# A change to a kernel

A Trainium2 kernel in raw Bass. Each change is traced through the code before it is run; then its result is given, and at the end why.

## The inputs

From the reference program:

~~~python
D_MODEL = 1024
BATCH = 1
SEQ = 256
DEPTH = 1
GRID_W = 64
CTX_LEN = 256
HEAD_DIM = 64
ROPE_THETA = 10000.0
NORM_EPS = 1e-6
Q_BLOCK = 128
DIFF_HEADS = 4
DIFF_V_DIM = 2 * HEAD_DIM
DIFF_WIDTH = DIFF_HEADS * DIFF_V_DIM
GQA_Q_HEADS = 8
GQA_KV_HEADS = 2
GQA_GROUP = GQA_Q_HEADS // GQA_KV_HEADS
GQA_WIDTH = GQA_Q_HEADS * HEAD_DIM
MIX_WIDTH = DIFF_WIDTH + GQA_WIDTH
GQA_KV_WIDTH = GQA_KV_HEADS * HEAD_DIM
IN_COLS = 3 * DIFF_WIDTH + GQA_WIDTH + 2 * GQA_KV_WIDTH
_IN_SPLITS = (DIFF_WIDTH, 2 * DIFF_WIDTH, 3 * DIFF_WIDTH,
              3 * DIFF_WIDTH + GQA_WIDTH, 3 * DIFF_WIDTH + GQA_WIDTH + GQA_KV_WIDTH)
PEER_HEADS = 8
PEER_N_KEYS = 128
PEER_N_EXPERTS = PEER_N_KEYS * PEER_N_KEYS
PEER_QUERY_DIM = 256
PEER_HALF = PEER_QUERY_DIM // 2
PEER_TOPK = 16
PEER_CHUNK = 128
DEPTH_2 = 2
MIX_WIDTH_2 = D_MODEL
FOURIER_WIDTH = MIX_WIDTH_2 // 2
N_HEADS = (MIX_WIDTH_2 - FOURIER_WIDTH) // HEAD_DIM
N_KV_HEADS = 2
KV_GROUP = N_HEADS // N_KV_HEADS
BLOCK = 128
def setup_inputs(seed=0):
    out = dict(first_inputs(seed))
    for name, value in second_inputs(seed + 1).items():
        if name != "x":
            out[name + "_2"] = value
    return out
def setup_inputs(seed=0):
    import zlib
    import numpy as np
    out = dict(_drawn_inputs(seed))
    spreads = {}
    factors = {'norm1_g': 8.0,
     'norm2_g': 8.0,
     'diff_lq1': 8.0,
     'diff_lq2': 3.224,
     'diff_subln_g': 7.713,
     'gqa_q_norm_g': 8.0,
     'gqa_k_norm_g': 8.0,
     'peer_wq': 3.511,
     'peer_subkeys': 3.488,
     'peer_u': 3.946,
     'peer_v': 3.521,
     'norm1_2': 3.694,
     'b_fourier_2': 3.774,
     'q_norm_2': 8.0,
     'k_norm_2': 8.0,
     'sink_2': 8.0,
     'g_fourier_out_2': 6.167,
     'g_attn_out_2': 5.327,
     'norm2_2': 5.524,
     'conv_b_2': 5.462}
    for name, (base, spread) in spreads.items():
        noise = np.random.default_rng([zlib.crc32(name.encode()), seed]).standard_normal(out[name].shape)
        drawn = base * np.exp(spread * noise) if base else spread * noise
        out[name] = __import__('jax').numpy.asarray(drawn.astype(out[name].dtype))
    for name, factor in factors.items():
        out[name] = (out[name] * factor).astype(out[name].dtype)
    return out
~~~

## The kernel

This version passes the check below. Parts that the changes do not touch are left out, as marked.

~~~python
from contextlib import ExitStack
import numpy as np
import concourse.bass as bass
from concourse import mybir
F32 = mybir.dt.float32
F32R = mybir.dt.float32r
U32 = mybir.dt.uint32
ALU = mybir.AluOpType
ACT = mybir.ActivationFunctionType
AX = mybir.AxisListType
P = 128
D = 1024
S = 256
NC = S // P
KD = D // P
EPS = 1e-6
HD = 64
# ... lines 18 to 23 left out
NKEY = 128
LAYERS = 2
# ... lines 26 to 31 stand in the diff
MOD_A = 4
MODA_ORDER = (0, 2, 1, 3)
# ... lines 34 to 43 left out
IP = sum(IN_PIECES)
def in_end(b):
# ... lines 46 to 55 stand in the diff
    + [(7 + UP + j, min(4, FT - 4 * j)) for j in range(DOWN)]
WO_AT = [(5 + n, 2 * half + q) for half in range(2) for n in range(2) for q in range(2)]
# ... lines 58 to 62 left out
P_O, P_UP, P_DOWN = slot_end(2), slot_end(6), slot_end(6 + UP)
assert slot_end(5) == P_O + 6
# ... lines 65 to 71 stand in the diff
STAGES = NC * PH
# ... lines 73 to 79 stand in the diff
    for name, w in widths.items():
        out[name] = (at, w)
# ... lines 82 to 89 left out
TB = 4
# ... lines 91 to 98 left out
        self.eng, self.sem, self.passed, self.base, self.n = eng, sem, passed, 0, 0
    def run(self, ins, settle=False):
        ins.then_inc(self.sem, 1)
        self.n += 1
        self.eng.wait_ge(self.sem, self.base + self.n)
        if settle:
            self.eng.sem_inc(self.passed, 1)
    def enter(self, var, per):
        self.start, self.per = self.base + self.n, per
# ... lines 108 to 111 left out
def program(nc, x, ctx, const, lpar, b1w, wq, sk, uv, lw, out):
    with ExitStack() as stack:
        def sb(name, shape, dt=F32):
            return stack.enter_context(nc.sbuf_tensor(name, shape, dt))
        def sem(name):
            return stack.enter_context(nc.semaphore(name))
        ring = sb("ring", [P, RING, SLOT])
        with nc.sbuf_tensor("arena", [P, 82 * 256], F32) as arena, nc.sbuf_tensor("hT", [P, KD, S], F32) as hT, \
                nc.sbuf_tensor("skb", [P, 2 * PH * NKEY], F32) as skb, nc.sbuf_tensor("wqb", [P, KD, 256], F32) as wqb:
            pass
        arena_r = sb("arena_r", [P, 82 * 256], F32R)
# ... lines 123 to 131 left out
        sm = sb("sm", [P, 512])
        ids = sb("ids", [P, 2, TOPK], U32)
# ... lines 134 to 139 stand in the diff
            a = of[:, kb * 256:kb * 256 + n]
            if len(shape) == 2:
                return a.rearrange("p (a b) -> p a b", a=shape[0])
            if len(shape) == 3:
                return a.rearrange("p (a b c) -> p a b c", a=shape[0], b=shape[1])
            return a
        def con(name):
            at, w = CO[name]
            return cst[:, at:at + w]
        def lpv(name):
            at, w = LO[name]
            return lp[:, at:at + w]
# ... lines 152 to 202 left out
        urow = area(8, NC, FW)
        qraw2 = area(12, NC, 512)
        kraw2 = area(16, NC, 128)
        qrow2 = area(17, NC, 512)
        krow2 = area(21, NC, 128)
        vrow2 = area(22, NC, 128)
        sqq2 = area(23, NC, 512)
# ... lines 210 to 220 stand in the diff
        hL = area(44, KD, S, of=arena_r)
        actH = area(0, FT, S, of=arena_r)
        actL = area(22, FT, S, of=arena_r)
        conv = area(52, 2, 2, S)
# ... lines 225 to 231 stand in the diff
        sil2 = small(8, 4)
        modc = small(48, 2)
# ... lines 234 to 240 left out
        rstd = small(32)
# ... lines 242 to 265 left out
        rope_t2 = [area(53, 512), area(55, 512)]
# ... lines 267 to 276 left out
        tile_done, tile_act, tile_dve = sem("tile_done"), sem("tile_act"), sem("tile_dve")
# ... lines 278 to 299 left out
        w_hi, w_lo, piece_used = sem("w_hi"), sem("w_lo"), sem("piece_used")
        stile_done, hi_out, lo_out = sem("stile_done"), sem("hi_out"), sem("lo_out")
        mix_tile, mix_hi, mix_lo = sem("mix_tile"), sem("mix_hi"), sem("mix_lo")
        act_prod, act_hi = sem("act_prod"), sem("act_hi")
        l_sc, l_masked, l_mx, l_exp, l_pt, l_pto, l_pv, l_pvo = (sem(n) for n in (
            "l_sc", "l_masked", "l_mx", "l_exp", "l_pt", "l_pto", "l_pv", "l_pvo"))
# ... lines 306 to 311 stand in the diff
            return ring[:, n % RING, :].rearrange("p (k n) -> p k n", k=KD)
        def lslot(j):
            return ring[:, (B1_SLOTS + j) % RING, :]
        def wait_slot(eng, n):
            eng.wait_ge(slot_in[n % RING], 16 * (n // RING + 1))
        def wait_lslot(eng, l, j):
            n = B1_SLOTS + j
            eng.wait_ge(slot_in[n % RING], l * (16 * LSLOTS // RING) + 16 * (n // RING + 1))
# ... lines 320 to 323 left out
        def transposes(pe, g0, tiles, off=0, base=0):
# ... lines 325 to 384 left out
        def row_tiles(rows, n=NC):
# ... lines 386 to 411 left out
        def out_high(act, *pieces):
            for p in pieces:
# ... lines 414 to 417 left out
                nc.scalar.activation(wHo[p % PIECES], out_raw(p), ACT.Copy).then_inc(wo_hi, 1)
# ... lines 419 to 424 left out
            return [[(hT[:, k, :], 0, 256, sc2[:, k:k + 1], modc[:, 24 + k, 0:1])] for k in range(KD)]
        def ops_lqk():
# ... lines 427 to 433 stand in the diff
        def weight_high(act, l, *pieces):
            for p in pieces:
                j, q = PIECE_AT[p]
                if q == 0:
                    wait_lslot(act, l, j)
                if p >= PIECES:
                    act.wait_ge(piece_used, l * PL + p - PIECES + 1)
                if P_O <= p < P_UP:
                    for kk in range(2):
                        cols_, k = slice(kk * 512, (kk + 1) * 512), 2 * q + kk
                        last = nc.scalar.activation(wH[p % PIECES][:, cols_], piece_raw(p)[:, cols_], ACT.Copy,
                                                    scale=lpv("gmix")[:, k:k + 1])
                    last.then_inc(w_hi, 1)
                    continue
                nc.scalar.activation(wH[p % PIECES], piece_raw(p), ACT.Copy).then_inc(w_hi, 1)
        def weight_rest(dve, l, *pieces):
            for p in pieces:
                dve.wait_ge(w_hi, l * PL + p + 1)
                if P_O <= p < P_UP:
                    for kk in range(2):
                        cols_, k = slice(kk * 512, (kk + 1) * 512), 2 * PIECE_AT[p][1] + kk
                        last = nc.vector.scalar_tensor_tensor(wL[p % PIECES][:, cols_], piece_raw(p)[:, cols_],
                                                              lpv("gmix")[:, k:k + 1],
                                                              wH[p % PIECES][:, cols_].bitcast(F32),
                                                              ALU.mult, ALU.subtract)
                    last.then_inc(w_lo, 1)
                    continue
                nc.vector.tensor_tensor(wL[p % PIECES], piece_raw(p), wH[p % PIECES].bitcast(F32), ALU.subtract)\
                    .then_inc(w_lo, 1)
# ... lines 463 to 471 left out
        def mix_part(dst, i):
            half, c, bank = MIX_TILES[i]
            return dst[:, 4 * half:4 * half + 4, c * P:(c + 1) * P], ps[:, bank, :].rearrange("p (k n) -> p k n", k=4)
        def mix_high(act, l, i):
            dst, src = mix_part(mixH, i)
            act.wait_ge(mix_tile, l * 4 + i + 1)
            nc.scalar.activation(dst, src, ACT.Copy).then_inc(mix_hi, 1)
        def mix_rest(dve, l, i):
            dst, src = mix_part(mixL, i)
            dve.wait_ge(mix_hi, l * 4 + i + 1)
            nc.vector.tensor_tensor(dst, src, mix_part(mixH, i)[0].bitcast(F32), ALU.subtract).then_inc(mix_lo, 1)
# ... lines 483 to 502 left out
        def heads_norm1(dve, V, run, variance, newton, rotate, cos1, sin1, rt, piece):
# ... lines 504 to 509 left out
            for raw, r0, nh, gain in ((gqraw, 0, 16, "gqn"), (gkraw, 16, 8, "gkn")):
                r3 = raw.rearrange("p c (h d) -> p (c h) d", d=HD)
# ... lines 512 to 526 left out
        def _(sp):
            head = CO["lam"][0]
            sp.dma_start(cst[:, 0:head], const[:, 0:head]).then_inc(const_in, 16)
            def b1_used(n):
                if n < MOD_A:
                    sp.wait_ge(a_raw, n + 1)
                    sp.wait_ge(a_lo, 2 * (n + 1))
                elif n in IN_SLOT:
                    sp.wait_ge(in_lo, in_end(IN_SLOT.index(n)))
                elif n in MODB_SLOT:
                    sp.wait_ge(mod_sum, KD * (MODB_SLOT.index(n) + 1))
                else:
# ... lines 539 to 552 stand in the diff
            for n in range(B1_SLOTS):
                if n >= RING:
                    b1_used(n - RING)
                w = 2048 if n == IN_SLOT[1] else SLOT
                sp.dma_start(ring[:, n % RING, 0:w], b1w[n, :, 0:w]).then_inc(slot_in[n % RING], 16)
                if n == 1:
                    sp.dma_start(ctxr, ctx.rearrange("(c p) d -> p c d", p=P)).then_inc(ctx_in, 16)
                    sp.dma_start(xr[:, :, :], x.rearrange("(c p) d -> p c d", p=P)).then_inc(x_in, 16)
                if n == MOD_A + 1:
                    sp.dma_start(cst[:, head:CW], const[:, head:CW]).then_inc(const2_in, 16)
            sp.dma_start(lps[:, :, :], lpar.rearrange("l p n -> p l n")).then_inc(lpar_in, 16)
            sp.wait_ge(modcol_done, MOD_A + MOD_B)
            sp.dma_start(wqb[:, :, :], wq[0, :, :].rearrange("p (k n) -> p k n", k=KD)).then_inc(wq_in, 16)
            sp.wait_ge(in_used, IP)
# ... lines 567 to 617 left out
        def _(pe):
# ... lines 619 to 863 left out
            with pe.Fori(0, LAYERS) as l:
# ... lines 865 to 868 left out
                def group(bank, w, lhs, rhs, n):
                    for k in range(n):
                        last = nc.tensor.matmul(ps[:, bank, 0:w], lhs(k), rhs(k), start=(k == 0), stop=(k == n - 1))
                    return last
                def split_tiles(g0, rows):
                    for k in range(KD):
                        g = g0 + k
                        if g % KD >= TB:
                            pe.wait_ge(lo_out, l * S_TILES + g - TB + 1)
                        for c in range(NC):
# ... lines 879 to 892 stand in the diff
                        if g0 is not None:
                            pe.wait_ge(lo_out, l * S_TILES + g0 + (q + 1) * kp)
                        products(p0 + q, [
# ... lines 896 to 905 left out
                for f in range(4):
# ... lines 907 to 948 stand in the diff
                def lvalues(m):
                    pe.wait_ge(l_pto, l * 8 + m + 1)
                    if m >= 1:
                        pe.wait_ge(l_pvo, l * 8 + m)
                    for g in range(2):
                        for kc in range(NC):
                            last = nc.tensor.matmul(ps[:, 4, g * HD:(g + 1) * HD],
                                                    PT2[:, m % 2, (2 * g + kc) * P:(2 * g + kc + 1) * P],
                                                    vrow2[:, kc, g * HD:(g + 1) * HD], start=(kc == 0), stop=(kc == 1))
                    last.then_inc(l_pv, 1)
                def turned(m):
                    pe.wait_ge(l_exp, l * 8 + m + 1)
                    if m >= 2:
                        pe.wait_ge(l_pto, l * 8 + m - 1)
                    for g in range(2):
                        for kc in range(NC):
                            at = (2 * g + kc) * P
                            last = nc.tensor.transpose(ps[:, 6 + m % 2, at:at + P], E2[:, m % 2, at:at + P], ident)
                    last.then_inc(l_pt, 1)
                def mix_tiles(i):
# ... lines 969 to 1019 stand in the diff
                    if ft >= 2:
                        pe.wait_ge(up_conv, l * 2 * FT + 2 * (ft - 2) + 2)
                    for t in range(2):
# ... lines 1023 to 1025 left out
                        for k in range(KD):
                            if ft == 0 and t == 0:
                                pe.wait_ge(lo_out, l * S_TILES + S_NORM2 + max(k + 1, TB + 1))
# ... lines 1029 to 1042 left out
        def _(act):
            chain = Chain(act, act_step, passed)
# ... lines 1045 to 1211 left out
            with act.Fori(0, LAYERS) as l:
# ... lines 1213 to 1223 left out
                for b in range(3):
# ... lines 1225 to 1227 left out
                    for c in range(NC):
                        src = ps[:, 4 + (2 * b + c) % 4, :]
                        if b == 0:
                            nc.scalar.activation(qraw2[:, c, :], src, ACT.Copy).then_inc(lproj_out, 1)
                        elif b == 1:
                            nc.scalar.activation(kraw2[:, c, :], src[:, 0:128], ACT.Copy)
                            nc.scalar.activation(vrow2[:, c, :], src[:, 128:256], ACT.Copy).then_inc(lproj_out, 1)
                        else:
                            nc.scalar.activation(urow[:, c, :], src, ACT.Copy).then_inc(lproj_out, 1)
                    if b == 1:
                        act.wait_ge(lproj_out, l * 6 + 4)
                        nc.scalar.activation(sqk2, kraw2, ACT.Square)
                        nc.scalar.activation(sqq2, qraw2, ACT.Square).then_inc(sq_done, 1)
                        weight_high(act, l, 8, 9)
                        roots(20, l * 4 + 7)
                        table(ACT.Exp)
# ... lines 1244 to 1251 stand in the diff
                        act.wait_ge(l_pt, l * 8 + m - 1)
                    for g in range(2):
                        nc.scalar.activation(E2[:, m % 2, g * S:(g + 1) * S], S2[:, m % 2, g * S:(g + 1) * S], ACT.Exp,
                                             bias=nmx[:, m % 2, g:g + 1], accum_out=zs[:, m % 2, g:g + 1])
# ... lines 1256 to 1284 stand in the diff
                roots(2, l * 4 + 9)
                table(ACT.Silu)
                tiles_high(act, l, S_NORM2, hH, lpv("n2"))
                weight_high(act, l, P_UP + 2)
                cv = lpv("conv").rearrange("p (f n) -> p f n", n=8)
                def gate(ft):
                    act.wait_ge(up_conv, l * 2 * FT + 2 * ft + 2)
                    if ft >= 2:
                        act.wait_ge(act_ready, l * FT + ft - 1)
                    nc.scalar.activation(sig[:, ft % 2, :], conv[:, ft % 2, 0, :], ACT.Silu).then_inc(silu_done, 1)
                def act_high(ft):
                    act.wait_ge(act_prod, l * FT + ft + 1)
                    nc.scalar.activation(actH[:, ft, :], sig[:, ft % 2, :], ACT.Copy).then_inc(act_hi, 1)
# ... lines 1298 to 1317 left out
        def _(dve):
            chain = Chain(dve, dve_step, passed)
# ... lines 1320 to 1330 left out
            def rotate(dst, src, cos, sin, nh, parts, t):
                half = HD // parts // 2
# ... lines 1333 to 1343 left out
                else:
                    s3 = src.rearrange("p (h s d) -> p h s d", s=2, d=half)
# ... lines 1346 to 1558 left out
            def products(n, c, ends=ENDS):
                for g, end in enumerate(ends):
                    start = ends[g - 1] if g else 0
                    for k in range(start, end):
                        dve.wait_ge(pair_in[k], 16 * n + 16)
                        V.tensor_tensor_reduce(out=urows[k], in0=urows[k], in1=hrow[:, c, :],
                                               scale=1.0, scalar=0.0, op0=ALU.mult, op1=ALU.add,
                                               accum_out=dots[:, c, k:k + 1]).then_inc(dots_ready, 1)
                        if k == start and g > 0:
                            weights(n, c, g - 1, ends)
                    if g == 0:
                        dve.wait_ge(prob_done, n + 1)
                        run(V.reciprocal(pz[:, c, 2:3], pz[:, c, 1:2]))
                weights(n, c, len(ends) - 1, ends)
# ... lines 1573 to 1601 left out
                run(V.scalar_tensor_tensor(xr[:, c, :], xr[:, c, :], rstd[:, c:c + 1], con("fg"), ALU.mult, ALU.mult))
            dve.wait_ge(lpar_in, 16)
            cos2 = con("cos2").rearrange("p (c d) -> p c d", c=2)
            sin2 = con("sin2").rearrange("p (c d) -> p c d", c=2)
            mask = con("mask").rearrange("p (c n) -> p c n", c=2)
            dve.sem_inc(l_x, 1)
            with dve.Fori(0, LAYERS) as l:
# ... lines 1609 to 1621 left out
                dve.wait_ge(l_par, l + 1)
# ... lines 1623 to 1641 stand in the diff
                leave(dve, ops_at(), T_BASE + L_AT, 1, off)
                leave(dve, ops_lqk(), T_BASE + L_QK, 1, off)
                def lrows(m):
                    c, j = m // 4, m % 4
                    dve.wait_ge(l_pv, l * 8 + m + 1)
                    for g in range(2):
                        last = V.tensor_scalar(mixr[:, c, 512 + (2 * j + g) * HD:512 + (2 * j + g + 1) * HD],
                                               ps[:, 4, g * HD:(g + 1) * HD], rz[:, m % 2, g:g + 1], None, ALU.mult)
# ... lines 1650 to 1656 stand in the diff
                    dve.wait_ge(l_sc, l * 8 + m + 1)
# ... lines 1658 to 1664 stand in the diff
                    run(V.tensor_reduce(nmx[:, m % 2, :], s3, AX.X, ALU.max))
# ... lines 1666 to 1669 left out
                for m in range(8):
# ... lines 1671 to 1673 left out
                    run(V.tensor_tensor(rz[:, m % 2, :], zs[:, m % 2, :], zk[:, m % 2, :], ALU.add))
                    run(V.reciprocal(rz[:, m % 2, :], rz[:, m % 2, :]))
                    if m + 2 < 8:
                        lmax(m + 2)
                    if m < 3:
# ... lines 1679 to 1714 stand in the diff
                tiles_rest(dve, l, S_NORM2, hL, hH, lpv("n2"))
                weight_rest(dve, l, P_UP + 2)
                cv = lpv("conv").rearrange("p (f n) -> p f n", n=8)
                def gated_value(ft):
                    dve.wait_ge(silu_done, l * FT + ft + 1)
                    V.tensor_tensor(sig[:, ft % 2, :], sig[:, ft % 2, :], conv[:, ft % 2, 1, :], ALU.mult)\
                        .then_inc(act_prod, 1)
                def act_rest(ft):
                    dve.wait_ge(act_hi, l * FT + ft + 1)
                    V.tensor_tensor(actL[:, ft, :], sig[:, ft % 2, :], actH[:, ft, :].bitcast(F32), ALU.subtract)\
                        .then_inc(act_ready, 1)
                for ft in range(FT):
                    for t in range(2):
                        dve.wait_ge(up_mid, l * 2 * FT + 2 * ft + t + 1)
# ... lines 1729 to 1751 left out
def table(n, d, theta, split):
    half = d // 2
    if split:
        freq = (np.float32(theta) ** (-np.arange(half, dtype=np.float32) / np.float32(half))).astype(np.float32)
        row, col = np.arange(n) // 64, np.arange(n) % 64
# ... lines 1757 to 1763 left out
def dft(n, scale):
# ... lines 1765 to 1767 left out
def kernel(**inp):
# ... lines 1769 to 1771 left out
    def chunks(m):
        return m.reshape(NC, P, -1).transpose(1, 0, 2).reshape(P, -1)
    def cols(vec):
        return vec.reshape(-1, P).T
    def rows(vec):
        return np.broadcast_to(vec.reshape(1, -1), (P, vec.size))
    def ktiles(w):
        return w.reshape(-1, P, w.shape[1]).transpose(1, 0, 2).reshape(P, -1)
# ... lines 1780 to 1788 left out
    cos1, sin1 = table(S, HD // 2, 10000.0, True)
    cos2, sin2 = table(S, HD, 10000.0, False)
    q, k = np.arange(S)[:, None], np.arange(S)[None, :]
    mask = np.where(np.abs(q - k) <= 128, 0.0, NEG).astype(np.float32)
    cs, sn = dft(S, S ** -0.5)
    cd, sd = dft(FW, FW ** -0.5)
    const = dict(
# ... lines 1796 to 1799 left out
        lam=rows(np.concatenate([a[n][0] for n in ("diff_lq1", "diff_lq2", "diff_lk1", "diff_lk2")])),
# ... lines 1801 to 1809 stand in the diff
    wout = np.concatenate([wout[0:512], swap_heads(wout[512:1024], 0)], axis=0)
    mods = [ktiles(wmod[:, i * 512:(i + 1) * 512]) for i in range(MODS)]
    early = {IN_SLOT[i]: ktiles(parts[n]) for i, n in enumerate(("dk", "kv", "gq", "dq", "dv"))}
# ... lines 1813 to 1818 left out
    for l in range(LAYERS):
        w2 = a["w_in_2"][l]
        wo = a["w_o_2"][l]
# ... lines 1822 to 1829 stand in the diff
                                     (j * 256 + i * P, FF + j * 256 + i * P)], axis=1))
        s += [ktiles(down[j * 512:(j + 1) * 512]) for j in range(DOWN)]
        lw.append(np.stack([slot_of(m) for m in s]))
# ... lines 1833 to 1848 left out
~~~

## The check

Each version is built for the chip and then run in the instruction-level simulator with its race detector on. The run must end, and the outputs must be finite and agree with the reference within bounds. A version can fail by a data race, a semaphore race, a deadlock, NaN or inf, wrong values, a read of memory that it has not written, or a refusal by the build. The simulator fills memory that was never written with NaN and refuses most reads of bytes that still belong to an earlier tile. The race detector takes semaphore waits and drains, with what follows from them, as order. Queue order serves between TensorE's matmuls and transposes, except in the row-tile case below; on another engine it does not order a compute instruction's write after an earlier compute instruction's read, whatever the distance. It also counts as data races, when nothing orders them, two engines on one PSUM bank and 32-partition quadrant, reads included; two matmuls from different row tiles of one tiling mode into one bank and quadrant; and two Pool instructions in which different Q7 cores both read or both write the same 16 partitions, the cores being counted from each operand's start partition. A wait on an engine's compute instruction covers its earlier compute instructions. Most reads of SBUF or PSUM bytes last written under another tensor's name are refused, padding included.

## Change 1, to the kernel above

~~~diff
--- before.py
+++ after.py
@@ -26,6 +26,8 @@
 FF = 2816
 FT = FF // P
 FW = 512
+HALF_S = S // 2 + 1
+DFT = 2 * HALF_S
 NEG = -3.0e38
 RING = 4
 SLOT = 4096
@@ -46,10 +48,10 @@
     return sum(IN_PIECES[:b + 1])
 UP = FF // 256
 DOWN = (FT + 3) // 4
-LAYER_STEPS = 75 + 2 * FT
+LAYER_STEPS = 79 + 2 * FT
 LSLOTS = 3 + 1 + 1 + 2 + UP + DOWN
 assert LSLOTS % RING == 0
-HALF_SLOTS = (1, 4, LSLOTS - 1)
+SLOT_WIDTH = {1: 2048, 3: 2048 + P, 4: 2048, LSLOTS - 1: 2048}
 PIECE = 1024
 PIECES = 3
 SPLIT = [(0, 4), (1, 2), (2, 4), (5, 4), (6, 4)] + [(7 + j, 4) for j in range(UP)] \
@@ -65,7 +67,8 @@
 assert PL % PIECES == 0
 S_NORM1, S_NORM2 = 0, 8
 S_TILES = 16
-MIX_TILES = ((0, 0, 0), (0, 1, 5), (1, 0, 2), (1, 1, 5))
+MIX_TILES = ((0, 0, 5), (0, 1, 3), (1, 0, 5), (1, 1, 5))
+MIX_BANK = ((2, 0), (6, 4))
 NS = 16
 GROUP = 4
 GROUPS = TOPK // GROUP
@@ -73,7 +76,7 @@
 ENDS = tuple(GROUP * (g + 1) for g in range(GROUPS))
 LAST_ENDS = (4, 8, 12, 14, 15, 16)
 CONST = dict(ident=128, c2=16, bmod=48, n1g=8, n2g=8, subg=1, sum4=2, lam=256, gqn=64, gkn=64,
-             cos1=128, sin1=128, cos2=128, sin2=128, iota=16, mask=512, dfts=1024, fg=1024)
+             cos1=128, sin1=128, cos2=128, sin2=128, iota=16, mask=512, dfts=2 * DFT, fg=1024, fsym=3)
 LPAR = dict(n1=8, n2=8, qn=64, kn=64, sink=8, gmix=8, bf=512, conv=FT * 8)
 def offsets(widths):
     out, at = {}, 0
@@ -134,6 +137,7 @@
         pos = sb("pos", [P, 2, TOPK], U32)
         sidx = sb("sidx", [P, 2, TOPK], U32)
         wk = sb("wk", [P, 2 * P])
+        rot = sb("rot", [P, 4, NC * HD])
         ps = stack.enter_context(nc.psum_tensor("ps", [P, 8, 512], F32))
         def area(kb, *shape, of=arena):
             n = int(np.prod(shape))
@@ -210,11 +214,11 @@
         sqk2 = area(27, NC, 128)
         qT2 = area(28, 4, S)
         kT2 = area(32, 1, S)
-        AT = area(33, 4, 512)
+        AT = area(33, 4, DFT)
         yT = area(41, 4, S)
         mixr = area(45, NC, 1024)
-        mixH = area(28, KD, S, of=arena_r)
-        mixL = area(36, KD, S, of=arena_r)
+        mixH = area(33, KD, S, of=arena_r)
+        mixL = area(12, KD, S, of=arena_r)
         S2 = area(0, 2, 512)
         E2 = area(4, 2, 512)
         PT2 = area(8, 2, 512)
@@ -225,7 +229,7 @@
         sig = area(56, 2, S)
         wH = [area(58 + 8 * i, PIECE, of=arena_r) for i in range(PIECES)]
         wL = [area(62 + 8 * i, PIECE, of=arena_r) for i in range(PIECES)]
-        junk_l = area(12, 512)
+        junk_l = area(23, 512)
         junk_v = area(32, D)
         junk = area(28, D)
         silu = small(8, 2)
@@ -306,6 +310,7 @@
         yt_done, yt_out = sem("yt_done"), sem("yt_out")
         l_yf, l_yfo, l_fo, l_oo, l_x = (sem(n) for n in ("l_yf", "l_yfo", "l_fo", "l_oo", "l_x"))
         up_mid, up_conv, silu_done, act_ready = (sem(n) for n in ("up_mid", "up_conv", "silu_done", "act_ready"))
+        l_wf = sem("l_wf")
         dn_out, l_par, out_done = sem("dn_out"), sem("l_par"), sem("out_done")
         block = stack.enter_context(nc.Block())
         def slot(n):
@@ -427,7 +432,7 @@
             return ([[(kT2[:, 0, :], 0, 256, None, None), (qT2[:, 0, :], 256, 512, None, None)]]
                     + [[(qT2[:, k, :], 0, 256, None, None)] for k in range(1, 4)])
         def ops_at():
-            return [[(AT[:, k, :], 0, 512, None, None)] for k in range(4)]
+            return [[(AT[:, k, :], 0, DFT, None, None)] for k in range(4)]
         def piece_raw(p):
             j, q = PIECE_AT[p]
             return lslot(j)[:, q * PIECE:(q + 1) * PIECE]
@@ -539,14 +544,14 @@
                     sp.wait_ge(wo_lo, 4 * (n - OUT_AT + 1))
             def l_used(l, j):
                 if j == 3:
-                    sp.wait_ge(yt_done, l * 4 + 4)
+                    sp.wait_ge(yt_done, l * 2 + 2)
                 elif j == 4:
                     sp.wait_ge(l_yf, l * 2 + 2)
                 else:
                     sp.wait_ge(w_lo, l * PL + slot_end(j))
             def load_layer(l, j):
                 n = B1_SLOTS + j
-                w = 2048 if j in HALF_SLOTS else SLOT
+                w = SLOT_WIDTH.get(j, SLOT)
                 src = lw[l, j, :, 0:w] if isinstance(l, int) else \
                     lw[bass.ds(l, 1), j, :, 0:w].rearrange("a p n -> (a p) n")
                 sp.dma_start(ring[:, n % RING, 0:w], src).then_inc(slot_in[n % RING], 16)
@@ -879,14 +884,15 @@
                             last = nc.tensor.matmul(ps[:, k % TB, c * P:(c + 1) * P], rows[:, c, k * P:(k + 1) * P],
                                                     scale_diag[:, c, :], start=True, stop=True)
                         last.then_inc(stile_done, 1)
-                def products(p, triples):
+                def products(p, triples, close=True):
                     pe.wait_ge(w_lo, l * PL + p + 1)
                     for dst, ah, al, cols_, first, end in triples:
                         nc.tensor.matmul(dst, ah, wH[p % PIECES][:, cols_], start=first, stop=False, skip_group_check=True)
                         nc.tensor.matmul(dst, ah, wL[p % PIECES][:, cols_], start=False, stop=False, skip_group_check=True)
                         last = nc.tensor.matmul(dst, al, wH[p % PIECES][:, cols_], start=False, stop=end,
                                                 skip_group_check=True)
-                    last.then_inc(piece_used, 1)
+                    if close:
+                        last.then_inc(piece_used, 1)
                 def rows_by(p0, w, banks, high, rest, g0=None):
                     kp = PIECE // w
                     for q in range(KD // kp):
@@ -907,42 +913,46 @@
                     g = T_BASE + L_AT + f
                     tile_free(pe, g, off)
                     for c in range(NC):
-                        last = nc.tensor.matmul(ps[:, g % TB, :], urow[:, c, f * P:(f + 1) * P],
-                                                con("dfts")[:, c * 512:(c + 1) * 512], start=(c == 0), stop=(c == 1))
+                        last = nc.tensor.matmul(ps[:, g % TB, 0:DFT], urow[:, c, f * P:(f + 1) * P],
+                                                con("dfts")[:, c * DFT:(c + 1) * DFT], start=(c == 0), stop=(c == 1))
                     last.then_inc(tile_done, 1)
+                def fourier(f):
+                    if f < 2:
+                        if f == 0:
+                            wait_lslot(pe, l, 3)
+                        else:
+                            pe.wait_ge(yt_out, l * 2 + 1)
+                        tables = lslot(3)
+                        waves = tables[:, f * 1024:(f + 1) * 1024].rearrange("p (k n) -> p k n", k=4)
+                        for i in range(2):
+                            part = ps[:, 5, i * HALF_S:(i + 1) * HALF_S]
+                            middle = f == 1 and i == 0
+                            for k in range(4 if middle else 0):
+                                nc.tensor.matmul(part, tables[:, 2048:2048 + P], AT[:, k, 0:HALF_S], start=(k == 0),
+                                                 stop=False, skip_group_check=True)
+                            for k in range(4):
+                                last = nc.tensor.matmul(part, waves[:, k, i * P:(i + 1) * P],
+                                                        AT[:, k, f * HALF_S:(f + 1) * HALF_S],
+                                                        start=(k == 0 and not middle), stop=(k == 3), skip_group_check=True)
+                        last.then_inc(yt_done, 1)
+                        return
+                    c = f - 2
+                    pe.wait_ge(yt_out, l * 2 + 2)
+                    pe.wait_ge(l_wf, 4 * l + 4)
+                    folded = lslot(4)[:, 2048:4096].rearrange("p (k n) -> p k n", k=4)
+                    group(2 + c, 512, lambda k: yT[:, k, c * P:(c + 1) * P], lambda k: folded[:, k, :], 4).then_inc(l_yf, 1)
                 pe.wait_ge(l_qk, l + 1)
                 transposes(pe, T_BASE + L_QK, [[krow2[:, c, :] for c in range(NC)]
                                                + [qrow2[:, c, 0:P] for c in range(NC)]]
                            + [[qrow2[:, c, k * P:(k + 1) * P] for c in range(NC)] for k in range(1, 4)], off)
+                fourier(0)
                 drained(L_QK + 4)
-                def fourier(f):
-                    if f < 4:
-                        if f == 0:
-                            wait_lslot(pe, l, 3)
-                        else:
-                            pe.wait_ge(yt_out, l * 4 + f)
-                        dft = lslot(3).rearrange("p (t k n) -> p t k n", t=2, k=4)
-                        for t in range(2):
-                            for k in range(4):
-                                last = nc.tensor.matmul(ps[:, 5, 0:S], dft[:, t, k, f * P:(f + 1) * P],
-                                                        AT[:, k, t * S:(t + 1) * S], start=(t == 0 and k == 0),
-                                                        stop=(t == 1 and k == 3))
-                        last.then_inc(yt_done, 1)
-                        return
-                    c = f - 4
-                    pe.wait_ge(yt_out, l * 4 + 4)
-                    if c == 0:
-                        wait_lslot(pe, l, 4)
-                    else:
-                        pe.wait_ge(l_yfo, 2 * l + 1)
-                    wf = lslot(4)[:, 0:2048].rearrange("p (k n) -> p k n", k=4)
-                    group(5, 512, lambda k: yT[:, k, c * P:(c + 1) * P], lambda k: wf[:, k, :], 4).then_inc(l_yf, 1)
                 def lscores(m):
                     c, j = m // 4, m % 4
                     if m >= 2:
                         pe.wait_ge(l_masked, l * 8 + m - 1)
                     for g in range(2):
-                        last = nc.tensor.matmul(ps[:, 2 * (m % 2) + g, 0:S],
+                        last = nc.tensor.matmul(ps[:, m % 2, g * S:(g + 1) * S],
                                                 qT2[g * HD:(g + 1) * HD, j, c * P:(c + 1) * P],
                                                 kT2[g * HD:(g + 1) * HD, 0, :], start=True, stop=True)
                     last.then_inc(l_sc, 1)
@@ -969,51 +979,49 @@
                     half, c, bank = MIX_TILES[i]
                     if half == 0:
                         pe.wait_ge(l_yfo, 2 * l + c + 1)
-                        pe.wait_ge(l_masked, l * 8 + 7)
                     else:
                         pe.wait_ge(l_pvo, l * 8 + 4 * c + 4)
-                        pe.wait_ge(l_masked, l * 8 + 8)
-                        if c == 1:
-                            pe.wait_ge(mix_lo, l * 4 + 2)
+                        pe.wait_ge(mix_lo, l * 4 + (3 if c == 1 else 1))
                     for k in range(4):
                         at = half * 512 + k * P
                         last = nc.tensor.transpose(ps[:, bank, k * P:(k + 1) * P], mixr[:, c, at:at + P], ident)
                     last.then_inc(mix_tile, 1)
-                def mix_products(i):
+                def mix_products(i, chunks=range(NC)):
                     half, n, q = i // 4, (i // 2) % 2, i % 2
-                    bank = (0, 2, 6, 4)[2 * half + n]
+                    bank = MIX_BANK[half][n]
                     products(P_O + i, [
                         (ps[:, bank + c, :], mixH[:, 4 * half + 2 * q + kk, c * P:(c + 1) * P],
                          mixL[:, 4 * half + 2 * q + kk, c * P:(c + 1) * P], slice(kk * 512, (kk + 1) * 512),
-                         q + kk == 0, q + kk == 2) for c in range(NC) for kk in range(2)])
+                         q + kk == 0, q + kk == 2) for c in chunks for kk in range(2)], chunks[-1] == NC - 1)
                 lscores(0)
                 lscores(1)
-                for m in range(6):
-                    lscores(m + 2)
-                    if m < 5:
-                        fourier(m)
+                for m in range(8):
+                    if m + 2 < 8:
+                        lscores(m + 2)
+                    if m < 3:
+                        fourier(m + 1)
+                    elif m == 3:
+                        mix_tiles(0)
+                        mix_tiles(1)
+                    else:
+                        pe.wait_ge(mix_lo, l * 4 + 2)
+                        if m == 6:
+                            pe.wait_ge(l_masked, l * 8 + 8)
+                            mix_tiles(2)
+                        mix_products(m - 4)
                     turned(m)
                     if m >= 1:
                         lvalues(m - 1)
-                fourier(5)
-                mix_tiles(0)
-                turned(6)
-                lvalues(5)
-                mix_tiles(1)
-                turned(7)
-                lvalues(6)
-                mix_tiles(2)
-                pe.wait_ge(mix_lo, l * 4 + 2)
-                mix_products(0)
                 lvalues(7)
-                mix_products(1)
                 pe.wait_ge(mix_lo, l * 4 + 3)
+                mix_products(4, (0,))
                 mix_tiles(3)
-                mix_products(2)
-                mix_products(3)
+                mix_products(5, (0,))
                 pe.wait_ge(mix_lo, l * 4 + 4)
-                for i in range(4, 8):
-                    mix_products(i)
+                mix_products(4, (1,))
+                mix_products(5, (1,))
+                mix_products(6)
+                mix_products(7)
                 pe.wait_ge(l_rows, 2 * l + 2)
                 split_tiles(S_NORM2, xr)
                 for ft in range(FT):
@@ -1244,8 +1252,21 @@
                 def mix_square(c, half):
                     return nc.scalar.activation(junk_l, mixr[:, c, half * 512:(half + 1) * 512], ACT.Square,
                                                 accum_out=ss[:, 2 * c + half:2 * c + half + 1])
+                def waves_out(f):
+                    act.wait_ge(yt_done, l * 2 + f + 1)
+                    src = ps[:, 5, 0:DFT].rearrange("p (t n) -> p t n", t=2)
+                    nc.scalar.activation(yT[:, 2 * f:2 * f + 2, 0:P], src[:, :, 0:P], ACT.Copy)
+                    if f == 0:
+                        last = nc.scalar.activation(yT[:, 0:2, P:S], src[:, :, P:0:-1], ACT.Copy)
+                    else:
+                        nc.scalar.activation(yT[:, 2, P:S], src[:, 0, P:0:-1], ACT.Copy, scale=con("fsym")[:, 2:3])
+                        last = nc.scalar.activation(yT[:, 3, P:S], src[:, 1, P:0:-1], ACT.Copy, scale=-1.0)
+                    last.then_inc(yt_out, 1)
+                weight_high(act, l, P_O, P_O + 1)
                 leave(act, ops_at(), T_BASE + L_AT, 0, off)
                 leave(act, ops_lqk(), T_BASE + L_QK, 0, off)
+                waves_out(0)
+                weight_high(act, l, P_O + 2)
                 for m in range(8):
                     act.wait_ge(l_mx, l * 8 + m + 1)
                     if m >= 2:
@@ -1256,29 +1277,29 @@
                         last = nc.scalar.activation(zk[:, m % 2, g:g + 1], lpv("sink")[:, 2 * (m % 4) + g:2 * (m % 4) + g + 1],
                                                     ACT.Exp, bias=nmx[:, m % 2, g:g + 1])
                     last.then_inc(l_exp, 1)
-                    if m < 4:
-                        act.wait_ge(yt_done, l * 4 + m + 1)
-                        nc.scalar.activation(yT[:, m, :], ps[:, 5, 0:S], ACT.Copy).then_inc(yt_out, 1)
-                    if m < 3:
-                        weight_high(act, l, P_O + m)
+                    if m == 0:
+                        waves_out(1)
                     act.wait_ge(l_pt, l * 8 + m + 1)
                     if m >= 2:
                         act.wait_ge(l_pv, l * 8 + m - 1)
                     nc.scalar.activation(PT2[:, m % 2, :], ps[:, 6 + m % 2, :], ACT.Copy).then_inc(l_pto, 1)
-                    if m >= 6:
-                        mix_high(act, l, m - 6)
-                mix_high(act, l, 2)
-                chain.run(mix_square(0, 0))
+                    if m == 3:
+                        mix_high(act, l, 0)
+                        mix_high(act, l, 1)
+                    if m == 4:
+                        chain.run(mix_square(0, 0))
+                        chain.run(mix_square(1, 0))
+                    if m >= 5:
+                        weight_high(act, l, P_O + m - 2)
+                    if m == 6:
+                        mix_high(act, l, 2)
                 chain.run(mix_square(0, 1))
-                weight_high(act, l, P_O + 3)
                 mix_high(act, l, 3)
-                weight_high(act, l, P_O + 4)
-                chain.run(mix_square(1, 0))
                 mix_square(1, 1).then_inc(sq_done, 1)
                 table(ACT.Sqrt)
-                weight_high(act, l, P_O + 5)
+                weight_high(act, l, P_O + 6)
                 roots(4, l * 4 + 8)
-                weight_high(act, l, *range(P_O + 6, P_UP + 2))
+                weight_high(act, l, *range(P_O + 7, P_UP + 2))
                 act.wait_ge(l_oo, 4 * l + 3)
                 squares(xr, ss, 0, 1)
                 act.sem_inc(sq_done, 1)
@@ -1623,19 +1644,43 @@
                 weight_rest(dve, l, 0)
                 tiles_rest(dve, l, S_NORM1, hL, hH, lpv("n1"))
                 weight_rest(dve, l, *range(1, P_O - 2))
+                def rotation(i, gain):
+                    run(V.tensor_tensor(rot[:, 2 * i, :].rearrange("p (c d) -> p c d", c=NC), cos2,
+                                        gain.unsqueeze(1).broadcast_to([P, NC, HD]), ALU.mult))
+                    halves = rot[:, 2 * i + 1, :].rearrange("p (c s d) -> p c s d", c=NC, s=2)
+                    sines = sin2.rearrange("p c (s d) -> p c s d", s=2)
+                    for s in range(2):
+                        other = gain[:, (1 - s) * HD // 2:(2 - s) * HD // 2]
+                        run(V.tensor_tensor(halves[:, :, s, :], sines[:, :, s, :],
+                                            other.unsqueeze(1).broadcast_to([P, NC, HD // 2]), ALU.mult))
+                def fold_fourier():
+                    wait_lslot(dve, l, 4)
+                    raw, folded = lslot(4)[:, 0:2048], lslot(4)[:, 2048:4096]
+                    for t in range(2):
+                        near, far = raw[:, t * 512:(t + 1) * 512], raw[:, 1024 + t * 512:1024 + (t + 1) * 512]
+                        plus, minus = folded[:, t * 512:(t + 1) * 512], folded[:, 1024 + t * 512:1024 + (t + 1) * 512]
+                        if t == 0:
+                            V.scalar_tensor_tensor(plus, far, con("fsym")[:, 0:1], near, ALU.mult, ALU.add).then_inc(l_wf, 1)
+                            V.scalar_tensor_tensor(minus, near, con("fsym")[:, 1:2], far, ALU.mult, ALU.add).then_inc(l_wf, 1)
+                        else:
+                            V.tensor_tensor(plus, near, far, ALU.add).then_inc(l_wf, 1)
+                            V.tensor_tensor(minus, far, near, ALU.subtract).then_inc(l_wf, 1)
+                rotation(0, lpv("qn"))
+                rotation(1, lpv("kn"))
+                fold_fourier()
                 dve.wait_ge(sq_done, l * 4 + 7)
                 run(V.tensor_reduce(ss[:, 0:16], sqq2.rearrange("p c (h d) -> p (c h) d", d=HD), AX.X, ALU.add))
                 run(V.tensor_reduce(ss[:, 16:20], sqk2.rearrange("p c (h d) -> p (c h) d", d=HD), AX.X, ALU.add))
                 variance(20, HD)
                 weight_rest(dve, l, P_O - 2, P_O - 1)
                 newton(20, l * 4 + 7)
-                for raw, r0, nh, gain in ((qraw2, 0, 16, "qn"), (kraw2, 16, 4, "kn")):
+                for raw, r0, nh in ((qraw2, 0, 16), (kraw2, 16, 4)):
                     r3 = raw.rearrange("p c (h d) -> p (c h) d", d=HD)
                     run(V.tensor_tensor(r3, r3, rstd[:, r0:r0 + nh].unsqueeze(2).broadcast_to([P, nh, HD]), ALU.mult))
-                    run(V.tensor_tensor(r3, r3, lpv(gain).unsqueeze(1).broadcast_to([P, nh, HD]), ALU.mult))
                 for c in range(NC):
-                    run(rotate(krow2[:, c, :], kraw2[:, c, :], cos2[:, c, :], sin2[:, c, :], 2, 1, rope_t2))
-                    last = rotate(qrow2[:, c, :], qraw2[:, c, :], cos2[:, c, :], sin2[:, c, :], 8, 1, rope_t2)
+                    own = slice(c * HD, (c + 1) * HD)
+                    run(rotate(krow2[:, c, :], kraw2[:, c, :], rot[:, 2, own], rot[:, 3, own], 2, 1, rope_t2))
+                    last = rotate(qrow2[:, c, :], qraw2[:, c, :], rot[:, 0, own], rot[:, 1, own], 8, 1, rope_t2)
                     if c == 0:
                         run(last)
                 last.then_inc(l_qk, 1)
@@ -1650,7 +1695,7 @@
                     last.then_inc(l_pvo, 1)
                 def fourier_rows(c):
                     dve.wait_ge(l_yf, 2 * l + c + 1)
-                    V.tensor_tensor(mixr[:, c, 0:512], ps[:, 5, :], lpv("bf"), ALU.add).then_inc(l_yfo, 1)
+                    V.tensor_tensor(mixr[:, c, 0:512], ps[:, 2 + c, :], lpv("bf"), ALU.add).then_inc(l_yfo, 1)
                 sink = lpv("sink").rearrange("p (j g) -> p j g", g=2)
                 def lmax(m):
                     c, j = m // 4, m % 4
@@ -1658,7 +1703,7 @@
                     if m >= 2:
                         dve.wait_ge(l_exp, l * 8 + m - 1)
                     s3 = S2[:, m % 2, :].rearrange("p (g n) -> p g n", g=2)
-                    V.scalar_tensor_tensor(s3, ps[:, 2 * (m % 2):2 * (m % 2) + 2, 0:S], HD ** -0.5,
+                    V.scalar_tensor_tensor(s3, ps[:, m % 2, :].rearrange("p (g n) -> p g n", g=2), HD ** -0.5,
                                            mask[:, c, :].unsqueeze(1).broadcast_to([P, 2, S]), ALU.mult, ALU.add)\
                         .then_inc(l_masked, 1)
                     dve.wait_ge(l_masked, l * 8 + m + 1)
@@ -1679,36 +1724,36 @@
                         weight_rest(dve, l, P_O + m)
                     if m >= 1:
                         lrows(m - 1)
-                    if m == 5:
+                    if m == 1:
                         fourier_rows(0)
+                    if m == 2:
+                        fourier_rows(1)
+                    if m == 3:
+                        mix_rest(dve, l, 0)
+                        mix_rest(dve, l, 1)
+                    if m >= 5:
+                        weight_rest(dve, l, P_O + m - 2)
                     if m == 6:
-                        fourier_rows(1)
-                        mix_rest(dve, l, 0)
-                    if m == 7:
-                        mix_rest(dve, l, 1)
                         mix_rest(dve, l, 2)
                 lrows(7)
-                weight_rest(dve, l, P_O + 3)
                 mix_rest(dve, l, 3)
-                weight_rest(dve, l, P_O + 4)
                 dve.wait_ge(sq_done, l * 4 + 8)
                 variance(4, FW)
-                weight_rest(dve, l, P_O + 5)
+                weight_rest(dve, l, P_O + 6)
                 newton(4, l * 4 + 8)
-                def mixed(half, n, bank):
+                def mixed(half, n):
                     dve.wait_ge(piece_used, l * PL + P_O + 4 * half + 2 * n + 2)
                     for c in range(NC):
                         dst, j = xr[:, c, n * 512:(n + 1) * 512], 2 * c + half
-                        V.scalar_tensor_tensor(dst, ps[:, bank + c, :], rstd[:, j:j + 1], dst, ALU.mult, ALU.add)\
+                        V.scalar_tensor_tensor(dst, ps[:, MIX_BANK[half][n] + c, :], rstd[:, j:j + 1], dst, ALU.mult, ALU.add)\
                             .then_inc(l_oo if half else l_fo, 1)
-                mixed(0, 0, 0)
-                weight_rest(dve, l, P_O + 6)
-                mixed(0, 1, 2)
+                mixed(0, 0)
                 weight_rest(dve, l, P_O + 7)
+                mixed(0, 1)
                 dve.wait_ge(l_fo, 4 * l + 4)
-                mixed(1, 0, 6)
+                mixed(1, 0)
                 weight_rest(dve, l, P_UP)
-                mixed(1, 1, 4)
+                mixed(1, 1)
                 weight_rest(dve, l, P_UP + 1)
                 dve.wait_ge(l_oo, 4 * l + 4)
                 normed(9)
@@ -1801,9 +1846,10 @@
         gqn=rows(a["gqa_q_norm_g"][0]), gkn=rows(a["gqa_k_norm_g"][0]),
         cos1=chunks(cos1), sin1=chunks(sin1), cos2=chunks(cos2), sin2=chunks(sin2),
         iota=rows(np.arange(16, dtype=np.float32)), mask=chunks(mask),
-        dfts=chunks(np.concatenate([cs, sn], axis=1)), fg=rows(a["final_norm_g"]),
+        dfts=chunks(np.concatenate([cs[:, 0:HALF_S], sn[:, 0:HALF_S]], axis=1)), fg=rows(a["final_norm_g"]),
+        fsym=np.stack([np.arange(P) > 0, -1.0 * (np.arange(P) > 0), np.where(np.arange(P) > 0, -1.0, 1.0)], axis=1),
         sum4=np.tile(np.eye(2, dtype=np.float32), (P // 2, 1)))
-    const = np.ascontiguousarray(np.concatenate([const[n] for n in CONST], axis=1))
+    const = np.ascontiguousarray(np.concatenate([const[n] for n in CONST], axis=1).astype(np.float32))
     win, wout, wmod = a["w_in"][0], a["w_out"][0], a["w_mod"][0]
     parts = dict(dq=win[:, 0:512], dk=win[:, 512:1024], dv=win[:, 1024:1536],
                  gq=swap_heads(win[:, 1536:2048], 1), kv=win[:, 2048:2304])
@@ -1822,8 +1868,12 @@
         wo = np.concatenate([wo[0:FW], swap_heads(wo[FW:], 0)], axis=0)
         up, down = a["w_up_2"][l], a["w_down_2"][l]
         s = [ktiles(swap_heads(w2[:, FW:FW + 512], 1)), ktiles(w2[:, FW + 512:]), ktiles(w2[:, 0:FW])]
-        s.append(np.concatenate([ktiles(cd), ktiles(-sd)], axis=1))
-        s.append(ktiles(a["w_fourier_2"][l]))
+        half = FW // 2
+        middle = np.concatenate([cd[0:P, half:half + 1], np.zeros((P, P - 1), np.float32)], axis=1)
+        s.append(np.concatenate([ktiles(cd[:, 0:half]), ktiles(sd[:, 0:half]), middle], axis=1))
+        wf = a["w_fourier_2"][l]
+        far = np.concatenate([wf[half:half + 1], wf[:half:-1]], axis=0)
+        s.append(np.concatenate([ktiles(wf[0:half]), ktiles(far)], axis=1))
         s += [ktiles(wo[:, i * 512:(i + 1) * 512]) for i in range(2)]
         for j in range(UP):
             s.append(np.concatenate([ktiles(up[:, at:at + P]) for i in range(2) for at in
~~~

### Trace

1. Hunks in order.
- Constants: HALF_S=129, DFT=258, LAYER_STEPS +4, SLOT_WIDTH {1:2048, 3:2176, 4:2048, last:2048}.
- MIX_TILES banks become 5,3,5,5. MIX_BANK=((2,0),(6,4)). dfts shrinks to 516 columns and fsym=3 is added.
- New SBUF tensor `rot`. AT is 4x258 at 33, mixH moves to 33, mixL to 12, junk_l to 23.
- New semaphore `l_wf`; ops_at takes 0..DFT.
- SP: slot 3 is freed by yt_done 2l+2.
- PE: `products` gets `close`; the DFT tiles are narrower; `fourier` has four steps, on banks 5,5,2,3; `lscores` moves to bank m%2; the mix order changes.
- ACT: `waves_out`, reordered weight_high, mix_high and squares.
- DVE: `rotation`, `fold_fourier`, gain multiplies dropped, bank changes in fourier_rows, lmax and mixed.
- Host: symmetric DFT tables, folded w_fourier.

2. LAYER_STEPS. `rotation` runs 1+2 steps, twice, giving 6. The two gain multiplies per layer are removed. The net is +4, which equals 79-75.

3. Space. `rot` adds 512 floats per partition. The constants go from dfts 1024 to 516, plus 3, so -505. Growth is 7 floats, 28 bytes. The full total cannot be formed from the printed lines.

4. Arena overlaps.
- mixH covers 33..41. AT covers 33 to about 37.03. ACT writes mixH at m=3, after `waves_out(1)` waited yt_done 2l+2, which covers the last PE read of AT. yT starts at 41, clear of mixH.
- mixL covers 12..20, over qraw2, kraw2 and part of qrow2. DVE writes it after mix_hi, which lies behind l_qk, the PE transposes and l_sc. Those waits order DVE's own old reads and PE's reads of qrow2.
- junk_l at 23..25 lies over sqq2. The DVE reduction of sqq2 precedes l_qk, and ACT writes junk_l at m=4. Its writes are separated by `chain.run`.

5. Is the folded algebra right? far[0]=wf[256] and far[k]=wf[512-k]. With fsym column 0, plus[0]=wf[0] and otherwise near+far. With column 1, minus[0]=wf[256] and otherwise far-near. The sine wave has Y[k]=C-S and Y[512-k]=C+S, so S multiplies far-near. Column 0 of sd is zero, and the middle table adds (-1)^n·u there, giving C[256]; every 128-row chunk has the same alternation, so one table serves four k. This is consistent. The mirrored part `P:0:-1` names 128 elements, 128 down to 1, for n=128..255; the sign is -1 for sine rows and +1 for row 0 of chunk 2. The values match. Whether the slicing helper accepts a negative step is not printed; the Trainium skill's VectorE page names step -1 as a step, and nothing shown refuses one on ScalarE.

6. Slot 4. DVE waits `wait_lslot(dve, l, 4)`, reads [0:2048] and writes [2048:4096]. The old slot-0 data there was released by w_lo before the DMA was issued, so the wait orders the write. PE waits `l_wf` at 4l+4, after four increments per layer. The refill waits l_yf 2l+2, after both PE reads. Slot 3 holds 2176 columns, exactly what `tables[:, 2048:2048 + P]` reaches.

7. `fourier(0)` now stands before `drained(L_QK + 4)`. Is AT complete? The four QK transposes reuse the four tile banks, so tile_free must find the four AT tiles out; its body is left out. Bank 5 last held urow's projection, read by ACT before urow could be used. Parts 0:129 and 129:258 stay in bank 5; the second start clears bits only after the first group has closed, and data stays.

8. `fourier(1)` waits yt_out 2l+1, so ACT has left bank 5. `fourier(2)` and `fourier(3)` write banks 2 and 3, drained earlier. DVE reads them in `fourier_rows`, and mix tile 1 in bank 3 waits l_yfo 2l+2. mix_products(0) in bank 2 waits mix_lo 4l+2, which follows both l_yfo counts.

9. `lscores`, run by hand. For m=0, g=0:
`ps[:, m % 2, g * S:(g + 1) * S]` is bank 0, columns 0:256, and the operands are `qT2[g * HD:(g + 1) * HD, ...]`, `kT2[g * HD:(g + 1) * HD, 0, :]`, partitions 0..63. For g=1 it is bank 0, columns 256:512, with operands from partitions 64..127. Both have K=64, so they sit in row tiles 0 and 64 of one tiling mode. Both output 128 partitions, so all four quadrants are shared. The removed line wrote `ps[:, 2 * (m % 2) + g, 0:S]`: banks 0 and 1, then 2 and 3, one bank per row tile.

10. Does anything separate the two matmuls? The only wait, `pe.wait_ge(l_masked, l * 8 + m - 1)`, stands before the g loop and only for m>=2. Between g=0 and g=1 there is no wait or drain, and `then_inc(l_sc, 1)` is on the last matmul alone. The check lets queue order serve between TensorE's matmuls and transposes, except for two matmuls from different row tiles of one tiling mode into one bank and quadrant. The Trainium skill's PSUM page says two TensorE writes from different row tiles of one mode into one bank and quadrant raise the collision error, and that disjoint addresses in a bank do not help. For m=1 the same holds in bank 1, and for m=7 again. The conflict is in the very first `lscores(0)` of layer 0.

11. Do other K=64 uses or later waits rescue it? No later wait can order two matmuls already issued side by side. `lvalues` contracts over 128 partitions, so its shared bank 4 is one row tile. `turned` uses 128-row transposes.

12. Deadlock in the new order. At m=1 PE issues `fourier(2)` before turned(1); it needs yt_out 2l+2, which ACT gives at m=0 right after l_exp, before its l_pt wait, and PE issued `fourier(1)` before turned(0). At m=3 the mix tiles need l_yfo 2l+2, from DVE at m=2. At m=4 PE waits mix_lo 4l+2, from DVE at m=3 after ACT's mix_high at m=3, which needs l_pt 4 and l_pv 2. PE had issued turned(3) and lvalues(2) by then. m=6: l_masked 8l+8 comes from lmax(7), at DVE m=5. mix_products(1) at m=5 and (2) at m=6 need pieces converted in the loop: P_O+1 early and P_O+2 at DVE m=2. mix_products(3), at m=7, needs P_O+3, converted at m=5. No cycle is visible.

13. Bank 0 for mix_products(2) at m=6: scores m=6 in bank 0 are read before l_masked 8l+7, and the wait is for 8l+8. Bank 1 is covered as well. Bank 6 for mix_products(4, (0,)) follows lvalues(7), behind l_pto 8l+8. `close` is false for chunks (0,) and true for (1,), so piece_used rises once per piece.

14. Weighing. The row-tile conflict in `lscores` is certain on every schedule and occurs in every m of both layers. Lesser risks are the negative slice at build time and left-out helper bodies. The numbers would probably be right, so the race detector is the expected stop: a PSUM bank conflict between the two head groups' matmuls in bank 0.

Verdict before the run: it fails with a data race (chance of passing: 5 in 100).

### Result

The version failed with a data race.

~~~text
PsumBankConflict: PSUM bank conflict (core 0): PE WRITE(ps) and the earlier PE WRITE(ps) both use PSUM bank 0, partitions 0-31, and nothing orders them: the earlier instruction is PE instruction #1811 and engine PE is only synchronized with PE instructions through #1802. PSUM collision: two Tensor Engine matmuls from different row tiles (stationary operands at SBUF partitions 0 and 64, tiling mode 64x128) write the same PSUM bank quadrant (partitions 0-127 and 0-127) without ordering. The PE array runs different row tiles of one tiling mode concurrently; on trn2 this is NRT error 1004 (PSUM_COLLISION) at 4 or more fp32 columns per matmul and silently wrong sums at 1-2 columns.
Prior Instruction I-2540 :  PE Matmult wait:S[tile_dve]>=R[PE_tmp_2536] out=[dt.float32@ps_set:[[4096, 128], [1, 256]]] in=[dt.float32@arena_set+8192:[[20992, 64], [1, 256]], dt.float32@arena_set+7168:[[20992, 64], [1, 128]]] start_tensor_calc=True stop_tensor_calc=True tile_size=(64, 128) tile_position=(0, 0) 
Current Instruction I-2541 :  PE Matmult out=[dt.float32@ps_set+256:[[4096, 128], [1, 256]]] in=[dt.float32@arena_set+1351680:[[20992, 64], [1, 256]], dt.float32@arena_set+1350656:[[20992, 64], [1, 128]]] start_tensor_calc=True stop_tensor_calc=True tile_size=(64, 128) tile_position=(64, 0)  update:S[l_sc]++1
~~~

## Trying a fix

Steps 9 and 10 found this fault. Instructions I-2540 and I-2541, tile positions (0, 0) and (64, 0), are `lscores(0)` at g=0 and g=1. Their outputs, `ps_set` and `ps_set+256`, share bank 0. PE #1811 has no wait behind #1802. A completion wait between the groups is needed.

~~~diff
--- before.py
+++ after.py
@@ -953,8 +953,9 @@
                         pe.wait_ge(l_masked, l * 8 + m - 1)
                     for g in range(2):
-                        last = nc.tensor.matmul(ps[:, m % 2, g * S:(g + 1) * S],
-                                                qT2[g * HD:(g + 1) * HD, j, c * P:(c + 1) * P],
-                                                kT2[g * HD:(g + 1) * HD, 0, :], start=True, stop=True)
-                    last.then_inc(l_sc, 1)
+                        if g == 1:
+                            pe.wait_ge(l_sc, l * 16 + 2 * m + 1)
+                        nc.tensor.matmul(ps[:, m % 2, g * S:(g + 1) * S],
+                                         qT2[g * HD:(g + 1) * HD, j, c * P:(c + 1) * P],
+                                         kT2[g * HD:(g + 1) * HD, 0, :], start=True, stop=True).then_inc(l_sc, 1)
                 def lvalues(m):
                     pe.wait_ge(l_pto, l * 8 + m + 1)
@@ -1700,5 +1701,5 @@
                 def lmax(m):
                     c, j = m // 4, m % 4
-                    dve.wait_ge(l_sc, l * 8 + m + 1)
+                    dve.wait_ge(l_sc, l * 16 + 2 * m + 2)
                     if m >= 2:
                         dve.wait_ge(l_exp, l * 8 + m - 1)
~~~

The g=1 matmul starts only after g=0 has completed, so the two row tiles never meet in a bank. Each score now raises `l_sc` twice, 16 per layer, and `lmax` waits for the second. Reuse of the bank stays behind `l_masked`, and banks 2 and 3 stay free for the Fourier rows. No space is added, and the PE wait depends on PE alone. The remaining risks are a left-out user of `l_sc` and a fault hidden later in the reordered layer. Chance of passing: 77 in 100.

The patched version passed the check.

The run confirms that the wait on `l_sc` at `l * 16 + 2 * m + 1` cures the conflict, and that the reordered layer passes; no chip ran it. The two-bank packing stays, and only the possible overlap of the g=0 and g=1 matmuls is given up. #1811 is the "earlier instruction" itself; PE had synchronized only through #1802. The left-out lines evidently hold no use of `l_sc` that the doubled count breaks. No other printed place needs the wait.

## Why change 1 failed

The deciding rule is the check's own, and the Trainium skill's PSUM page gives it for the chip: matmuls from different row tiles of one tiling mode may not write one bank and quadrant unordered, even at separate columns. Before the change, `2 * (m % 2) + g` gave each row tile its own bank. A chip is harmed: each matmul has 256 fp32 columns, and at 4 or more the page gives error 1004.

The trace in hindsight. Steps 9 and 10 decided it, and they hold. Step 7 rested on the left-out body of `tile_free`, and step 8 on that of `drained`. The build accepted the slice `P:0:-1`, which closes step 5's doubt. The failing run stopped at the first scores. The patched version ran both layers to the end with the folded algebra, the mirrored copies and the order of step 12 unchanged, and it agrees with the reference within bounds.

To carry over. When a change packs PSUM outputs into fewer banks, compare the operands' start partitions of the matmuls that now share a bank and quadrant. If they are different row tiles of one tiling mode with no wait between them, separate columns do not keep them apart.
